# A change to a kernel

A Trainium2 kernel in Tile. Each change is traced through the code before it is run; then its result is given, and at the end why.

## The inputs

From the reference program:

~~~python
D_MODEL = 1024
BATCH = 1
SEQ = 1024
DEPTH = 1
N_Q_HEADS = 8
N_KV_HEADS = 2
HEAD_DIM = 64
Q_GROUP = N_Q_HEADS // N_KV_HEADS
ATTN_WIDTH = N_Q_HEADS * HEAD_DIM
KV_WIDTH = N_KV_HEADS * HEAD_DIM
WINDOW = 128
BLOCK = 128
N_BUCKETS = 32
MAX_DISTANCE = 128
NEG_INF = -1e30
SSM_WIDTH = D_MODEL // 2
SSM_GROUP = 16
SSM_GROUPS = SSM_WIDTH // SSM_GROUP
SSM_STATE = 64
DT_MIN = 1e-3
DT_MAX = 1e-1
N_BRANCHES = 2
D_FF = 4 * D_MODEL
IN_WIDTH = ATTN_WIDTH + 2 * KV_WIDTH + SSM_WIDTH + N_BRANCHES * D_MODEL
SPLITS = (ATTN_WIDTH, ATTN_WIDTH + KV_WIDTH, ATTN_WIDTH + 2 * KV_WIDTH,
          ATTN_WIDTH + 2 * KV_WIDTH + SSM_WIDTH, ATTN_WIDTH + 2 * KV_WIDTH + SSM_WIDTH + D_MODEL)
RMS_EPS = 1e-6
kernel_name = "hybrid_swa_sink_s5_gated_block"
_drawn_inputs = setup_inputs
def setup_inputs(seed: int = 0) -> dict:
    key = jax.random.key(seed)
    ks = jax.random.split(key, 24)
    f32 = jnp.float32
    nrm = lambda k, shape, scale: jax.random.normal(k, shape, f32) * scale
    n_idx = jnp.arange(SSM_STATE, dtype=f32)
    return {
        "x": jax.random.normal(ks[0], (BATCH, SEQ, D_MODEL), f32),
        "norm_mix_pre": 1.0 + nrm(ks[1], (DEPTH, D_MODEL), 0.05),
        "norm_mix_post": 1.0 + nrm(ks[2], (DEPTH, D_MODEL), 0.05),
        "norm_mlp_pre": 1.0 + nrm(ks[3], (DEPTH, D_MODEL), 0.05),
        "norm_mlp_post": 1.0 + nrm(ks[4], (DEPTH, D_MODEL), 0.05),
        "w_in": nrm(ks[5], (DEPTH, D_MODEL, IN_WIDTH), D_MODEL ** -0.5),
        "rel_bias": nrm(ks[6], (N_BUCKETS, N_Q_HEADS), 0.5),
        "sinks": nrm(ks[7], (DEPTH, N_Q_HEADS), 0.5),
        "lam_re": -0.5 + nrm(ks[8], (DEPTH, SSM_GROUPS, SSM_STATE), 0.02),
        "lam_im": math.pi * n_idx + nrm(ks[9], (DEPTH, SSM_GROUPS, SSM_STATE), 0.02),
        "log_dt": jax.random.uniform(ks[10], (DEPTH, SSM_GROUPS), f32,
                                     math.log(DT_MIN), math.log(DT_MAX)),
        "b_re": nrm(ks[11], (DEPTH, SSM_GROUPS, SSM_STATE, SSM_GROUP), SSM_GROUP ** -0.5),
        "b_im": nrm(ks[12], (DEPTH, SSM_GROUPS, SSM_STATE, SSM_GROUP), SSM_GROUP ** -0.5),
        "c_re": nrm(ks[13], (DEPTH, SSM_GROUPS, SSM_GROUP, SSM_STATE), SSM_STATE ** -0.5),
        "c_im": nrm(ks[14], (DEPTH, SSM_GROUPS, SSM_GROUP, SSM_STATE), SSM_STATE ** -0.5),
        "d_skip": nrm(ks[15], (DEPTH, SSM_WIDTH), 1.0),
        "w_glu": nrm(ks[16], (DEPTH, SSM_WIDTH, SSM_WIDTH), SSM_WIDTH ** -0.5),
        "w_attn_branch": nrm(ks[17], (DEPTH, ATTN_WIDTH, D_MODEL), ATTN_WIDTH ** -0.5),
        "w_ssm_branch": nrm(ks[18], (DEPTH, SSM_WIDTH, D_MODEL), SSM_WIDTH ** -0.5),
        "w_out": nrm(ks[19], (DEPTH, D_MODEL, D_MODEL), D_MODEL ** -0.5),
        "w_ff_in": nrm(ks[20], (DEPTH, D_MODEL, D_FF), D_MODEL ** -0.5),
        "w_ff_out": nrm(ks[21], (DEPTH, D_FF, D_MODEL), D_FF ** -0.5),
    }
def setup_inputs(seed=0):
    import zlib
    import numpy as np
    out = dict(_drawn_inputs(seed))
    spreads = {}
    factors = {'sinks': 23.348, 'lam_re': 64.0, 'b_re': 2.729, 'b_im': 2.8, 'c_re': 2.741, 'c_im': 2.772}
    for name, (base, spread) in spreads.items():
        noise = np.random.default_rng([zlib.crc32(name.encode()), seed]).standard_normal(out[name].shape)
        drawn = base * np.exp(spread * noise) if base else spread * noise
        out[name] = __import__('jax').numpy.asarray(drawn.astype(out[name].dtype))
    for name, factor in factors.items():
        out[name] = (out[name] * factor).astype(out[name].dtype)
    return out
~~~

## The kernel

This version passes the check below. Parts that the changes do not touch are left out, as marked.

~~~python
import itertools
import math
from contextlib import ExitStack
import concourse.bass as bass
from concourse import mybir
from concourse.masks import make_identity
F32 = mybir.dt.float32
F32R = mybir.dt.float32r
I32 = mybir.dt.int32
BF16 = mybir.dt.bfloat16
AF = mybir.ActivationFunctionType
ALU = mybir.AluOpType
D = 1024
L = 1024
P = 128
NH, NKV, DH, G = 8, 2, 64, 4
NBK = 32
SW = 512
EPS = 1e-6
C_Q, C_K, C_U, C_GA, C_GS = 0, 512, 768, 1280, 2304
NC = 16
TWO_PI = (6.28125, 1.9350051879882812e-3, 3.0199159795074593e-07)
W_OUT_PASSES = ((0, 1, 2), (3, 4, 5), (6, 7))
GELU_C = math.sqrt(2.0 / math.pi)
class Recorder:
    def __init__(self, ops, eng):
        self.ops, self.eng = ops, eng
    def __getattr__(self, name):
        return lambda *a, **k: self.ops.append(lambda: getattr(self.eng, name)(*a, **k))
class WeightQueue:
    RAW, HL = 2, 3
    def __init__(self, blk, raws):
        self.blk = blk
        self.raws = raws
        self.loaded = []
        self.n_load = 0
        self.in_use = 0
        self.ready = []
        self.pending = []
        self.live = 0
        self.ready_ring = 0
        self.halves = []
    def load(self, n=RAW):
        while self.in_use < n and self.n_load < len(self.raws):
            src, shape, own = self.raws[self.n_load]
            raw = self.blk.rawp.tile([P, 2048], F32, tag="raw", name="raw")
            n_pieces = src.shape[1] // 1024
            if self.n_load < 2:
# ... lines 49 to 51 left out
                self.load_half()
            else:
                self.blk.nc.sync.dma_start(out=raw[:, 0:n_pieces * 1024], in_=src)
            self.loaded.append((raw, [(i, shape, own[i]) for i in range(n_pieces)]))
            self.n_load += 1
            self.in_use += 1
    def load_half(self):
        out, src = self.halves.pop(0)
        self.blk.nc.sync.dma_start(out=out, in_=src)
    def pump(self, n=99):
        self.flush()
        while self.loaded and n:
            n -= 1
            raw, pieces = self.loaded[0]
            i, shape, own = pieces[0]
            if not own and self.live + self.ready_ring >= self.HL:
                break
            pieces.pop(0)
            last = not pieces
            if last:
                self.loaded.pop(0)
            src = raw[:, i * 1024:(i + 1) * 1024]
            if len(shape) == 2:
                src = src.rearrange("p (k c) -> p k c", k=shape[0])
            piece, lo = self.blk.split_w(src, shape, own)
            self.ready.append((piece, not own))
            self.ready_ring += not own
            self.pending.append((lo, last))
    def flush(self):
        for lo, last in self.pending:
            lo()
            self.in_use -= last
        self.pending = []
        self.load()
    def get(self):
        if not self.ready:
            self.pump()
        self.flush()
        piece, ring = self.ready.pop(0)
        self.live += ring
        self.ready_ring -= ring
        return piece
    def done(self, n=1):
        self.live -= n
class Block:
    def __init__(self, ctx, tc, I, out):
        self.tc, self.nc, self.I, self.out = tc, tc.nc, I, out
        pool = lambda name, bufs, **kw: ctx.enter_context(tc.tile_pool(name=name, bufs=bufs, **kw))
# ... lines 100 to 104 left out
        self.rawp = pool("raw", 2)
        self.hlp = pool("hl", 3)
        self.sm = pool("sm", 3)
        self.psp = pool("ps", 8, space=bass.MemoryType.PSUM)
        self.dram = pool("dram", 1, space=bass.MemoryType.DRAM)
        self.side = []
        self.credit = 0
        self.lo_eng = None
        self.wq = WeightQueue(self, self.weights())
    def big(self, shape, dt=F32R):
        return self.b16.tile([P] + shape, dt, tag="b16", name="b16")
    def r(self, shape, dt=F32):
        return self.r8.tile([P] + shape, dt, tag="r8", name="r8")
    def t(self, shape, dt=F32):
        return self.t2.tile([P] + shape, dt, tag="t2", name="t2")
    def small(self, n, name):
        return self.sm.tile([P, n], F32, tag=name, name=name)
    def q(self, shape, dt=F32):
        return self.r4.tile([P] + shape, dt, tag="r4", name="r4")
    def ps(self):
        return self.psp.tile([P, 512], F32, tag="ps", name="ps")
    def split_w(self, src, shape, own=None):
        nc = self.nc
        if own:
            hi, lo = own(shape)
        else:
            hi = self.hlp.tile([P] + shape, F32R, tag="hi", name="hi")
            lo = self.hlp.tile([P] + shape, F32R, tag="lo", name="lo")
        nc.scalar.activation(out=hi, in_=src, func=AF.Copy)
        eng = self.lo_eng or nc.vector
        return (hi, lo), lambda: eng.tensor_tensor(out=lo, in0=src, in1=hi.bitcast(F32), op=ALU.subtract)
    def split(self, src, hi, lo, scale=None, eng=None):
        nc = self.nc
        if scale is None:
            nc.scalar.activation(out=hi, in_=src, func=AF.Copy)
            (eng or nc.vector).tensor_tensor(out=lo, in0=src, in1=hi.bitcast(F32), op=ALU.subtract)
        else:
            nc.scalar.activation(out=hi, in_=src, func=AF.Copy, scale=scale)
            nc.vector.scalar_tensor_tensor(out=lo, in0=src, scalar=scale, in1=hi.bitcast(F32),
                                           op0=ALU.mult, op1=ALU.subtract)
    def mm3(self, ps, terms, first=True, last=True):
        n = len(terms)
        for i, ((ah, al), (bh, bl)) in enumerate(terms):
            self.nc.tensor.matmul(ps, lhsT=ah, rhs=bh, start=first and i == 0, stop=False)
            self.nc.tensor.matmul(ps, lhsT=ah, rhs=bl, start=False, stop=False)
            self.nc.tensor.matmul(ps, lhsT=al, rhs=bh, start=False, stop=last and i == n - 1)
    def tick(self, n=1):
        self.credit = min(self.credit, 0) + n
        while self.credit > 0 and self.side:
            try:
                cost = next(self.side[0])
                if cost == "wait":
                    return
                self.credit -= cost
            except StopIteration:
                self.side.pop(0)
    def drain(self):
        while self.side:
            self.tick()
    def weights(self):
        I = self.I
        col, row, half = [8, P], [D], [G, 256]
        none = (None, None)
        def keep(pool, which):
            def own(shape):
                both = pool([2] + shape, F32R)
                return both[:, 0], both[:, 1]
            return tuple(own if i in which else None for i in range(2))
        win = lambda i: (I["win"][i], col, none)
        out = [win(i) for i in range(5)]
        for dp in range(4):
            out += [(I["wab"][dp], half, none), win(5 + dp)]
        out += [win(9 + dp) for dp in range(4)]
        out.append((I["wglu"], half, none))
        for h in range(2):
            out += [(I["wsb"][i], half, none) for i in range(2)]
        for _ in W_OUT_PASSES:
            out += [(I["wout"][k], row, none) for k in range(4)]
        ff1 = lambda c, own=none: (I["ff1"][c], col, own)
        ff2 = lambda c, own=none: (I["ff2"][c], row, own)
        out += [ff1(0), ff1(1, keep(self.big, (1,))), ff2(0)]
        for c in range(1, NC - 1):
            out += [ff1(c + 1), ff2(c)]
        return out + [ff2(NC - 1, keep(self.r, (0, 1)))]
    def consts(self):
        nc, c = self.nc, self.const
        self.ident = c.tile([P, P], F32, name="ident")
        make_identity(nc, self.ident)
        warm = self.small(1, "warm")
        nc.vector.memset(warm, 1.0)
        nc.scalar.activation(out=warm, in_=warm, func=AF.Sqrt)
        self.ones = c.tile([P, P], F32, name="ones")
        nc.gpsimd.memset(self.ones, 1.0)
        self.gn = c.tile([P, 20], F32, name="gn")
        self.sink, self.dsk = self.gn[:, 8:16], self.gn[:, 16:20]
    def square(self, src, acc):
        junk = self.t([D], BF16)
        self.nc.scalar.activation(out=junk, in_=src, func=AF.Square, accum_out=acc)
    def rstds(self, ss, n):
        nc = self.nc
        ms, s0, r0, e, r1 = (self.small(3, a)[:, 0:n] for a in ("ms", "s0", "r0", "e", "r1"))
        nc.vector.tensor_scalar(out=ms, in0=ss[:, 0:n], scalar1=1.0 / D, scalar2=EPS, op0=ALU.mult, op1=ALU.add)
        nc.scalar.activation(out=s0, in_=ms, func=AF.Sqrt)
        nc.vector.reciprocal(out=r0, in_=s0)
        nc.vector.tensor_tensor(out=e, in0=r0, in1=r0, op=ALU.mult)
        nc.vector.tensor_tensor(out=e, in0=e, in1=ms, op=ALU.mult)
        nc.vector.tensor_scalar(out=e, in0=e, scalar1=-0.5, scalar2=1.5, op0=ALU.mult, op1=ALU.add)
        nc.vector.tensor_tensor(out=r1, in0=r0, in1=e, op=ALU.mult)
        return r1
    def to_T(self, src, hi, lo, o):
        for b in range(2):
            ps = self.ps()
            for k in range(4):
                self.nc.tensor.transpose(ps[:, k * P:(k + 1) * P], src[:, (4 * b + k) * P:(4 * b + k + 1) * P], self.ident)
            v = ps.rearrange("p (k t) -> p k t", k=4)
            self.split(v, hi[:, 4 * b:4 * b + 4, o:o + P], lo[:, 4 * b:4 * b + 4, o:o + P])
    def x_load(self, q):
        nc, I = self.nc, self.I
        x, xt = self.r([2, D]), self.r([8, 256])
        for a in range(2):
            nc.sync.dma_start(out=x[:, a], in_=I["x"][0, q * 256 + a * P:q * 256 + a * P + P])
            if q == 0 and a == 0:
                nc.sync.dma_start(out=self.gn, in_=I["gn"])
        if q == 0:
            nc.sync.dma_start(out=xt[:, 0:4], in_=I["xt"][q, :, 0:4])
            self.wq.load(1)
            self.wq.load_half()
            nc.sync.dma_start(out=xt[:, 4:8], in_=I["xt"][q, :, 4:8])
        else:
            nc.sync.dma_start(out=xt, in_=I["xt"][q])
        self.xq[q] = x, xt
    def x_stats(self, q):
        ss = self.small(2, "ssq")
        for a in range(2):
            self.square(self.xq[q][0][:, a], ss[:, a:a + 1])
        r = self.rstds(ss, 2)
        dg = self.t([2, P])
        for a in range(2):
            self.nc.vector.tensor_scalar(out=dg[:, a], in0=self.ident, scalar1=r[:, a:a + 1], scalar2=None, op0=ALU.mult)
        self.xdiag[q] = dg
    def x_scale(self, q):
        nc = self.nc
        ps = self.ps()
        nc.tensor.matmul(ps[:, 0:256], lhsT=self.ones, rhs=self.xdiag[q].rearrange("p a t -> p (a t)"), start=True, stop=True)
        xt = self.xq[q][1]
        hi, lo = self.hT[q // 2]
        ts = slice(q % 2 * 256, q % 2 * 256 + 256)
        late = None
        for b in range(4):
            ks = slice(2 * b, 2 * b + 2)
            for k in range(2 * b, 2 * b + 2):
                nc.vector.scalar_tensor_tensor(out=xt[:, k], in0=xt[:, k], scalar=self.gn[:, k:k + 1], in1=ps[:, 0:256], op0=ALU.mult, op1=ALU.mult)
            nc.scalar.activation(out=hi[:, ks, ts], in_=xt[:, ks], func=AF.Copy)
            if late:
                late()
            late = lambda ks=ks: nc.vector.tensor_tensor(out=lo[:, ks, ts], in0=xt[:, ks], in1=hi[:, ks, ts].bitcast(F32), op=ALU.subtract)
        late()
    def proj(self, piece, h, x=None):
        gen = self.proj_halves(piece, h, x)
        for ps in gen:
            pass
        return ps
    def proj_halves(self, piece, h, x=None):
        ps = self.ps()
        wh, wl = piece
        xh, xl = (x or self.hT)[h]
        for kk in range(2):
            self.mm3(ps, [((wh[:, k, :], wl[:, k, :]), (xh[:, k, :], xl[:, k, :])) for k in range(4 * kk, 4 * kk + 4)],
                     kk == 0, kk == 1)
            if kk == 0:
                self.wq.flush()
            yield ps
    def q_evac(self, ps, g, h):
        qh, ql = self.qa
        sl = slice(4 * h, 4 * h + 4)
        self.split(ps.rearrange("p (n t) -> p n t", n=4), qh[:, sl, g, :], ql[:, sl, g, :], scale=DH ** -0.5)
    def k_evac(self, ps, h):
        sl = slice(512 * h, 512 * h + 512)
        self.split(ps, self.kT[:, 0, sl], self.kT[:, 1, sl])
    def v_evac(self, vt, h):
        nc = self.nc
        pt = self.ps()
        for b in range(4):
            nc.tensor.transpose(pt[:, b * P:(b + 1) * P], vt[:, b * P:(b + 1) * P], self.ident)
        pv = pt.rearrange("p (b c) -> p b c", b=4)
        self.split(pv, self.v[:, 0, 4 * h:4 * h + 4, :], self.v[:, 1, 4 * h:4 * h + 4, :])
    def qkv(self):
        nc = self.nc
        self.lo_eng = self.nc.gpsimd
        self.xq, self.xdiag = {}, {}
        self.hT = [(self.big([8, 512]), self.big([8, 512])) for _ in range(2)]
        self.x_load(0)
        self.wq.load()
        self.x_load(1)
        self.wq.load_half()
        self.x_load(2)
        self.small_loads()
        self.x_stats(0)
        self.wq.pump(2)
        self.x_scale(0)
        self.x_load(3)
        self.wq.pump(1)
        self.x_stats(1)
        self.qa = (self.big([8, G, P]), self.big([8, G, P]))
        pieces = [self.wq.get() for _ in range(3)]
        bias = self.bias_setup()
        even = [(g, k, p) for k in range(8) for g in range(3) for p in range(2)]
        head = [(0, 0, 0), (1, 0, 0), (0, 1, 0), (1, 1, 0)]
        for k in range(2, 8):
            head += [(0, k, 0), (1, k, 0), (0, k - 2, 1)]
        head += [(0, 6, 1), (0, 7, 1)] + [(1, k, 1) for k in range(8)] + [(2, k, p) for p in range(2) for k in range(8)]
        for qt in range(4):
            h = qt // 2
            if qt % 2 == 0:
                ps = [self.ps() for _ in range(3)]
            ts = slice(qt % 2 * 256, qt % 2 * 256 + 256)
            xh, xl = self.hT[h]
            seq = even if qt else head
            for n, (g, k, p) in enumerate(seq):
                wh, wl = pieces[g]
                o = ps[g][:, ts]
                first = not any(e[0] == g for e in seq[:n])
                last = not any(e[0] == g for e in seq[n + 1:])
                if p:
                    nc.tensor.matmul(o, lhsT=wl[:, k], rhs=xh[:, k, ts], start=first, stop=last)
                else:
                    nc.tensor.matmul(o, lhsT=wh[:, k], rhs=xh[:, k, ts], start=first, stop=False)
                    nc.tensor.matmul(o, lhsT=wh[:, k], rhs=xl[:, k, ts], start=False, stop=last)
                if n == (28 if qt else 39) and qt + 1 < 4:
                    self.x_scale(qt + 1)
                    if qt + 2 < 4:
                        self.x_stats(qt + 2)
            if qt == 3:
                self.lo_eng = None
            if qt % 2:
                for g in range(3):
                    self.q_evac(ps[g], g, h)
                    if h:
                        self.wq.done()
                        self.wq.pump()
            if qt:
                next(bias)
        piece = self.wq.get()
        for h in range(2):
            ps = self.proj(piece, h)
            if h:
                self.wq.done()
                self.wq.pump()
            self.q_evac(ps, 3, h)
        self.kT = self.r([2, L], F32R)
        piece = self.wq.get()
        for h in range(2):
            ps = self.proj(piece, h)
            if h:
                self.wq.done()
                self.wq.pump()
            self.k_evac(ps, h)
        next(bias, None)
        piece = self.wq.get()
        vt = []
        for h in range(2):
            vt.append(self.t([512]))
            ps = self.proj(piece, h)
            if h:
                self.wq.done()
                self.wq.pump()
            self.nc.scalar.activation(out=vt[h], in_=ps, func=AF.Copy)
        self.v = self.r([2, 8, P], F32R)
        for h in range(2):
            self.v_evac(vt[h], h)
    def small_loads(self):
        ro = self.t([P + NH])[0:NBK]
        self.oh, self.rb = ro[:, 0:P], ro[:, P:P + NH]
        self.nc.sync.dma_start(out=ro, in_=self.I["ohrb"])
    def table_loads(self):
        self.tabA, self.tabB = self.r([2048]), self.r([2048])
        self.nc.sync.dma_start(out=self.tabA[:, 0:1072], in_=self.I["ssm"])
    def bias_setup(self):
        nc = self.nc
        yield
        ps = self.ps()
        nc.tensor.matmul(ps[0:NH, 0:P], lhsT=self.rb, rhs=self.oh, start=True, stop=True)
        vec = self.t([3, P])[0:NH]
        nc.vector.memset(vec, -1e30)
        nc.vector.tensor_copy(vec[:, 1, :], ps[0:NH, 0:P])
        self.nsink = self.const.tile([P, NH], F32, name="nsink")
        nc.vector.tensor_scalar(out=self.nsink, in0=self.sink, scalar1=-1.0, scalar2=None, op0=ALU.mult)
        yield
        w = 3 * P - 1
        vd = self.dram.tile([NH, P, w], F32, name="vecd")
        vec = vec.rearrange("h a j -> h (a j)")[:, 0:w]
        nc.sync.dma_start(out=vd, in_=vec.unsqueeze(1).to_broadcast([NH, P, w]))
        yield
        self.bias = self.r([NH, 256])
        nc.sync.dma_start(
            out=self.bias,
            in_=bass.AP(vd.tensor, vd.offset + P - 1, [[w - 1, P], [P * w, NH], [1, 256]]),
        )
    def a_scores(self, n, kv, st):
        nc = self.nc
        qh, ql = self.qa
        kk, k0, b0 = (256, (n - 1) * P, 0) if n else (P, 0, P)
        S, mx = st["S"], st["mx"]
        pr = slice(kv * DH, kv * DH + DH)
        for gp in range(2):
            ps = self.ps().rearrange("p (g s) -> p g s", g=2)
            for gi in range(2):
                g = gp * 2 + gi
                h = kv * G + g
                self.mm3(ps[:, gi, 0:kk], [((qh[pr, n, g, :], ql[pr, n, g, :]),
                                            (self.kT[pr, 0, k0:k0 + kk], self.kT[pr, 1, k0:k0 + kk]))])
            for gi in range(2):
                h = kv * G + gp * 2 + gi
                nc.vector.tensor_tensor_reduce(
                    out=S[:, h, 0:kk], in0=ps[:, gi, 0:kk], in1=self.bias[:, h, b0:256],
                    op0=ALU.add, op1=ALU.max, scale=1.0, scalar=-3.0e38, accum_out=mx[:, h:h + 1])
    def a_softmax(self, n, kv, st):
        nc = self.nc
        kk = 256 if n else P
        S = st["S"]
        hs = slice(kv * G, kv * G + G)
        nm, rs, es, rd = (self.small(G, a) for a in ("nm", "rs", "es", "rd"))
        nc.vector.scalar_tensor_tensor(out=nm, in0=st["mx"][:, hs], scalar=-1.0, in1=self.nsink[:, hs], op0=ALU.mult, op1=ALU.min)
        nc.vector.tensor_tensor(out=es, in0=self.sink[:, hs], in1=nm, op=ALU.add)
        for g in range(G):
            h = kv * G + g
            nc.scalar.activation(out=S[:, h, 0:kk], in_=S[:, h, 0:kk], func=AF.Exp,
                                 bias=nm[:, g:g + 1], accum_out=rs[:, g:g + 1])
        nc.scalar.activation(out=es, in_=es, func=AF.Exp)
        nc.vector.tensor_tensor(out=rs, in0=rs, in1=es, op=ALU.add)
        nc.vector.reciprocal(out=rd, in_=rs)
        nc.gpsimd.tensor_tensor(out=S[:, hs, 0:kk], in0=S[:, hs, 0:kk],
                                in1=rd.unsqueeze(2).to_broadcast([P, G, kk]), op=ALU.mult)
    def a_trans(self, n, kv, st):
        for c in range(2 if n else 1):
            PT = self.q([2, 512], F32R)
            st["PT", kv, c] = PT
            ps = self.ps()
            for g in range(G):
                self.nc.tensor.transpose(ps[:, g * P:(g + 1) * P], st["S"][:, kv * G + g, c * P:(c + 1) * P], self.ident)
            self.split(ps, PT[:, 0, :], PT[:, 1, :])
    def a_pv(self, n, kv, st):
        qh, ql = self.qa
        nch = 2 if n else 1
        po = self.ps()
        kb = n - nch + 1
        PT = [st["PT", kv, c] for c in range(nch)]
        self.mm3(po, [((self.v[:, 0, kb + c, :], self.v[:, 1, kb + c, :]),
                       (PT[c][:, 0, :], PT[c][:, 1, :])) for c in range(nch)])
        pr = slice(kv * DH, kv * DH + DH)
        pv = po.rearrange("p (g t) -> p g t", g=G)
        self.split(pv[pr], qh[pr, n, :, :], ql[pr, n, :, :])
    def attention(self, filler):
        def fill(n):
            for _ in range(n):
                next(filler, None)
        prev = None
        for n in range(9):
            st = {}
            if n < 8:
                st = {"S": self.r([NH, 256]), "mx": self.small(NH, "mx")}
                self.a_scores(n, 0, st)
            if prev:
                self.a_trans(n - 1, 0, prev)
            if n < 8:
                self.a_softmax(n, 0, st)
            fill(1)
            if n < 8:
                self.a_scores(n, 1, st)
            if prev:
                self.a_pv(n - 1, 0, prev)
                self.a_trans(n - 1, 1, prev)
            if n < 8:
                self.a_softmax(n, 1, st)
            fill(1 if n else 2)
            if prev:
                self.a_pv(n - 1, 1, prev)
            prev = st
    def cmul(self, eng, o_re, o_im, a, b, tmp):
        tt = eng.tensor_tensor
        (ar, ai), (br, bi) = a, b
        if o_re is not None:
            tt(out=o_re, in0=ar, in1=br, op=ALU.mult)
            tt(out=tmp[0], in0=ai, in1=bi, op=ALU.mult)
        if o_im is not None:
            tt(out=o_im, in0=ar, in1=bi, op=ALU.mult)
            tt(out=tmp[1], in0=ai, in1=br, op=ALU.mult)
        if o_re is not None:
            tt(out=o_re, in0=o_re, in1=tmp[0], op=ALU.subtract)
        if o_im is not None:
            tt(out=o_im, in0=o_im, in1=tmp[1], op=ALU.add)
    def dexp(self, v, x, new):
        n, r, p = new(), new(), new()
        ni = self.const.tile([P, 16], I32, name="ssm_i")
        v.tensor_scalar(out=x, in0=x, scalar1=-87.0, scalar2=88.5, op0=ALU.max, op1=ALU.min)
        v.tensor_scalar(out=n, in0=x, scalar1=1.4426950408889634, scalar2=12582912.0, op0=ALU.mult, op1=ALU.add)
        v.tensor_scalar(out=n, in0=n, scalar1=-12582912.0, scalar2=None, op0=ALU.add)
        v.scalar_tensor_tensor(out=r, in0=n, scalar=-0.693359375, in1=x, op0=ALU.mult, op1=ALU.add)
        v.scalar_tensor_tensor(out=r, in0=n, scalar=2.12194440e-4, in1=r, op0=ALU.mult, op1=ALU.add)
        v.tensor_scalar(out=p, in0=r, scalar1=1.0 / 5040, scalar2=None, op0=ALU.mult)
        for k in (720, 120, 24, 6, 2):
            v.scalar_tensor_tensor(out=p, in0=p, scalar=1.0 / k, in1=r, op0=ALU.add, op1=ALU.mult)
        v.scalar_tensor_tensor(out=p, in0=p, scalar=1.0, in1=r, op0=ALU.add, op1=ALU.mult)
        v.tensor_scalar(out=p, in0=p, scalar1=1.0, scalar2=None, op0=ALU.add)
        v.tensor_scalar(out=ni, in0=n, scalar1=127.0, scalar2=8388608.0, op0=ALU.add, op1=ALU.mult)
        v.tensor_tensor(out=p, in0=p, in1=ni.bitcast(F32), op=ALU.mult)
        return p
    def ssm_tables(self):
        nc = self.nc
        ops = []
        v, act = Recorder(ops, nc.vector), Recorder(ops, nc.scalar)
        def play(cost=1):
            for op in ops:
                op()
                yield cost
            ops.clear()
        A, B = self.tabA, self.tabB
        at = [1328]
        def new(n=16):
            at[0] += n
            return A[:, at[0] - n:at[0]]
        four = lambda v: v.rearrange("p (c q e) -> p c q e", c=v.shape[1] // 256, q=16)
        self.GW = self.const.tile([P, 3, 11, 16], F32, name="GW")
        lam, BC, CC = A[:, 0:48], four(A[:, 48:560]), four(A[:, 560:1328])
        PW = B[:, 0:288].rearrange("p (c t q) -> p c t q", c=2, t=9)
        BB, tb = four(B[:, 288:800]), four(B[:, 800:1312])
        BD = [v_.rearrange("p (q e) -> p q e", q=16) for v_ in (B[:, 800:1312], A[:, 48:560])]
        lr, li = lam[:, 0:16], lam[:, 16:32]
        dt = self.dexp(v, lam[:, 32:48], new)
        th, ld = new(), new()
        v.tensor_tensor(out=ld, in0=lr, in1=dt, op=ALU.mult)
        v.tensor_tensor(out=th, in0=li, in1=dt, op=ALU.mult)
        yield from play()
        mag = self.dexp(v, ld, new)
        ops1 = list(ops)
        ops.clear()
        n = new()
        v.tensor_scalar(out=n, in0=th, scalar1=1.0 / (2 * math.pi), scalar2=12582912.0, op0=ALU.mult, op1=ALU.add)
        v.tensor_scalar(out=n, in0=n, scalar1=-12582912.0, scalar2=None, op0=ALU.add)
        for c in TWO_PI:
            v.scalar_tensor_tensor(out=th, in0=n, scalar=-c, in1=th, op0=ALU.mult, op1=ALU.add)
        v.tensor_scalar(out=th, in0=th, scalar1=-3.1415925, scalar2=3.1415925, op0=ALU.max, op1=ALU.min)
        sc = new(32)
# ... lines 548 to 579 left out
        v.tensor_tensor(out=fi, in0=fi, in1=den, op=ALU.mult)
        fb = lambda a: a.unsqueeze(2).to_broadcast([P, 16, 16])
        self.cmul(v, BB[:, 0], BB[:, 1], (fb(fr), fb(fi)), (BC[:, 0], BC[:, 1]), (tb[:, 0], tb[:, 1]))
        tmp = new(128).rearrange("p (c t q) -> p c t q", c=2, q=16)
        bc = lambda a, m: a.to_broadcast([P, m, 16])
        def powers(r_, i_, frm, k, to, m):
            k, s_, d = slice(k, k + 1), slice(frm, frm + m), slice(to, to + m)
            self.cmul(v, r_[:, d], i_[:, d], (bc(r_[:, k], m), bc(i_[:, k], m)), (r_[:, s_], i_[:, s_]), (tmp[:, 0, 0:m], tmp[:, 1, 0:m]))
# ... lines 588 to 591 left out
        self.w1d = self.dram.tile([2, P, 2, 8, P], F32, name="w1d")
        pw4 = lambda c, q0, nq, t0, nt: PW[:, c, t0:t0 + nt, q0:q0 + nq].rearrange("p t q -> p q t").unsqueeze(3).to_broadcast([P, nq, nt, 16])
        bb = lambda c: BB[:, c].unsqueeze(2).to_broadcast([P, 16, 8, 16])
        a = (pw4(0, 0, 16, 0, 8), pw4(1, 0, 16, 0, 8))
        T_ = [self.r([16, 8, 16]) for _ in range(2)]
        Vs = [self.r([16, 8, 16]) for _ in range(2)]
        self.cmul(nc.gpsimd, Vs[0], None, a, (bb(0), bb(1)), (T_[0], T_[0]))
        half = lambda v_, i: v_[:, 8 * i:8 * i + 8]
        for i in range(2):
            self.cmul(v, None, half(Vs[1], i), [half(x, i) for x in a], (half(bb(0), i), half(bb(1), i)), (None, half(T_[1], i)))
# ... lines 602 to 617 left out
        dg = self.const.tile([P, 16], F32, name="dg")
        v.tensor_reduce(out=dg, in_=self.ident.rearrange("p (b e) -> p e b", e=16), axis=mybir.AxisListType.X, op=ALU.add)
        yield from play()
        self.kd = self.dram.tile([SW, 240], F32, name="kd")
        self.qd = self.dram.tile([2, 2, DH, 8, 2, P], F32, name="qd")
        T_ = B[:, 1312:1888].rearrange("p (q t e) -> p q t e", q=4, t=9)
        def kernel_part(q4, Q):
            ps = self.ps()
            for q in range(4):
                o = ps[32 * q:32 * q + 32, 0:P]
                for ri in range(2):
                    nc.tensor.matmul(o, lhsT=BD[ri][:, 4 * q4 + q, :], rhs=Q[ri][:, q, 0:8, :].rearrange("p t d -> p (t d)"),
                                     start=ri == 0, stop=ri == 1, tile_position=(0, 32 * q))
            return ps
        def kernel_out(q4, ps):
            ks = self.t([240])
            kv = ks[:, 112:240]
            nc.gpsimd.memset(ks[:, 0:112], 0.0)
            nc.vector.tensor_copy(kv, ps[:, 0:P])
            nc.vector.scalar_tensor_tensor(out=kv[:, 0:16], in0=dg, scalar=self.dsk[:, q4:q4 + 1], in1=kv[:, 0:16], op0=ALU.mult, op1=ALU.add)
            nc.sync.dma_start(out=self.kd[P * q4:P * q4 + P], in_=ks)
        def v_trans(ri, hf):
            pss = []
            for b in range(2):
                ps = self.ps()
                for k in range(4):
                    nc.tensor.transpose(ps[:, k * P:(k + 1) * P], Vs[ri][:, 8 * hf + 4 * b + k].rearrange("p t c -> p (t c)"), self.ident)
                pss.append(ps)
            return pss
        def v_out(ri, hf, pss):
            W = self.r([8, P])
            for b in range(2):
                nc.scalar.activation(out=W[:, 4 * b:4 * b + 4, :], in_=pss[b].rearrange("p (k s) -> p k s", k=4), func=AF.Copy)
            nc.sync.dma_start(out=self.w1d[hf, :, ri], in_=W)
        for q4 in range(4):
            q0 = 4 * q4
            a = (pw4(0, q0, 4, 0, 9), pw4(1, q0, 4, 0, 9))
            cc = lambda c: CC[:, c, q0:q0 + 4].unsqueeze(2).to_broadcast([P, 4, 9, 16])
            Q = [self.q([4, 9, 16]) for _ in range(2)]
            self.cmul(v, Q[0], None, a, (cc(0), cc(1)), (T_, T_))
# ... lines 658 to 671 left out
    def u_proj(self):
        nc = self.nc
        self.ud = self.dram.tile([SW, 8, P], F32, name="ud")
        for cp in range(2):
            ut = self.r([2, 8, P])
            for ci in range(2):
                piece = self.wq.get()
                for h in range(2):
                    for i, ps in enumerate(self.proj_halves(piece, h)):
                        if i == 1:
                            if h:
                                self.wq.done()
                                self.wq.pump()
                            nc.scalar.activation(out=ut[:, ci, :, 64 * h:64 * h + 64], in_=ps.rearrange("p (k j) -> p j k", j=8), func=AF.Copy)
                            if h:
# ... lines 687 to 689 left out
    def ssm(self):
# ... lines 691 to 693 left out
        self.zd = self.dram.tile([SW, 8, P], F32, name="zd")
        def load1(hf):
            xT[hf], W1[hf] = self.r([16, P]), self.r([2, 8, P])
            nc.sync.dma_start(out=W1[hf], in_=self.w1d[hf])
            udv = self.ud[256 * hf:256 * hf + 256].rearrange("(g c) j k -> j c g k", c=16)
            for j in range(8):
                nc.sync.dma_start(out=xT[hf][(7 - j) * 16:(8 - j) * 16], in_=udv[j])
        def load2(hf):
            T[hf], Q[hf] = self.r([16, P]), self.r([16, P])
            nc.sync.dma_start(out=Q[hf], in_=self.qd[hf].rearrange("c s q a t -> (c s) (q a) t"))
            kd = self.kd[256 * hf:256 * hf + 256]
            for r in range(8):
                src = bass.AP(kd.tensor, kd.offset + 16 * r, [[240, 16], [16 * 240, 16], [1, P]])
                nc.sync.dma_start(out=T[hf][r * 16:(r + 1) * 16], in_=src)
        def inputs(hf):
            F[hf] = self.r([2, 8, P])
            nc.gpsimd.memset(F[hf][:, :, :, 0:1], 0.0)
            for ri in range(2):
                for qb in range(2):
                    ps = self.ps().rearrange("p (q k) -> p q k", q=4)
                    for q in range(4):
                        for a in range(2):
                            nc.tensor.matmul(ps[a * DH:a * DH + DH, q, :], lhsT=W1[hf][:, ri, qb * 4 + q, a * DH:a * DH + DH],
                                             rhs=xT[hf][:, 2 * (qb * 4 + q) + a, :], start=True, stop=True)
                    nc.scalar.activation(out=F[hf][:, ri, qb * 4:qb * 4 + 4, 1:P], in_=ps[:, :, 0:P - 1], func=AF.Copy)
        tmp = self.q([2, 2, 256])
        def macc(hf, dst, src, i, n):
            v = nc.gpsimd if hf else nc.vector
            qs = slice(8 * hf, 8 * hf + 8)
            g = lambda c: self.GW[:, c, i, qs].unsqueeze(2).to_broadcast([P, 8, n])
            gb = self.GW[:, 0, i, qs].unsqueeze(1).unsqueeze(3).to_broadcast([P, 2, 8, n])
            t1, t2 = (tmp[:, hf, a, 0:16 * n].rearrange("p (c q n) -> p c q n", c=2, q=8) for a in range(2))
            v.tensor_tensor(out=t1, in0=src, in1=gb, op=ALU.mult)
            v.tensor_tensor(out=t2[:, 0], in0=src[:, 1], in1=g(2), op=ALU.mult)
            v.tensor_tensor(out=t2[:, 1], in0=src[:, 0], in1=g(1), op=ALU.mult)
            v.tensor_tensor(out=t1, in0=t1, in1=t2, op=ALU.add)
            v.tensor_tensor(out=dst, in0=dst, in1=t1, op=ALU.add)
        def scan(hf):
            Fv = F[hf].rearrange("p c q (a b) -> p c q a b", b=8)
            for b in range(1, 8):
                macc(hf, Fv[:, :, :, :, b], Fv[:, :, :, :, b - 1], 0, 16)
                yield "wait"
            for j, i in ((1, 7), (2, 8), (4, 9), (8, 10)):
                macc(hf, Fv[:, :, :, j:16, 7], Fv[:, :, :, 0:16 - j, 7], i, 16 - j)
                yield "wait"
            for b in range(7):
                macc(hf, Fv[:, :, :, 1:16, b], Fv[:, :, :, 0:15, 7], b, 15)
                yield "wait"
        def stack(hf):
            for ri in range(2):
                t1 = tmp[:, hf].rearrange("p a x -> p (a x)")
                t1 = t1.rearrange("p (q k) -> p q k", q=4)
                qs = slice(4 * ri, 4 * ri + 4)
                eng = nc.gpsimd if hf else nc.vector
                eng.tensor_copy(t1[DH:P], F[hf][0:DH, 1, qs])
                eng.tensor_copy(F[hf][0:DH, 1, qs], F[hf][DH:P, 0, qs])
                eng.tensor_copy(F[hf][DH:P, 0, qs], t1[DH:P])
                yield "wait"
        def outputs(hf):
            for gb in range(4):
# ... lines 754 to 766 left out
                nc.scalar.activation(out=w, in_=w, func=AF.Tanh, scale=GELU_C)
                g4 = lambda a: a.rearrange("p (g k) -> p g k", g=4)
                v.scalar_tensor_tensor(out=zt[:, gb % 2:8:2, :], in0=g4(w), scalar=1.0, in1=g4(ps), op0=ALU.add, op1=ALU.mult)
                yield "wait"
# ... lines 771 to 777 left out
        for _ in range(4):
# ... lines 779 to 783 left out
        for step in (scan(1), stack(1)):
            for _ in step:
                pass
        for _ in scan(0):
            yield 8
# ... lines 789 to 792 left out
        for _ in range(5):
            yield "wait"
        yield from outputs(1)
    def stage1(self):
        nc = self.nc
        self.md = self.dram.tile([D, L], F32, name="md")
        qh, ql = self.qa
        for dp in range(4):
            ab = self.wq.get()
            for di in range(2):
                d = dp * 2 + di
                piece = self.wq.get()
                for h in range(2):
# ... lines 806 to 809 left out
                    if h:
                        self.wq.done()
                        self.wq.pump()
                    pa = self.ps()
                    cs = slice(di * P, di * P + P)
# ... lines 815 to 818 left out
                    if (di, h) == (1, 1):
                        self.wq.done()
                        self.wq.pump()
                    nc.vector.tensor_tensor(out=sg, in0=sg, in1=pa, op=ALU.mult)
                    nc.sync.dma_start(out=self.md[d * P:(d + 1) * P, 512 * h:512 * h + 512], in_=sg)
    def glu(self):
# ... lines 825 to 837 left out
        for mp in range(2):
            wh, wl = self.wq.get()
            for mi in range(2):
                m = mp * 2 + mi
                cs = slice(mi * P, mi * P + P)
                for h in range(2):
                    ks = slice(64 * h, 64 * h + 64)
                    part = lambda z: z.rearrange("p (i k) -> p i k", i=8)[:, :, ks]
                    ps = self.ps()
                    self.mm3(ps, [((wh[:, k, cs], wl[:, k, cs]), (part(zh[k // 2][:, k % 2]), part(zl[k // 2][:, k % 2]))) for k in range(4)])
                    if (mi, h) == (1, 1):
                        self.wq.done()
                        self.wq.pump()
                    sg = self.t([8, 64])
                    nc.scalar.activation(out=sg, in_=ps.rearrange("p (i k) -> p i k", i=8), func=AF.Sigmoid, scale=0.5)
# ... lines 853 to 855 left out
    def gates(self):
        self.sig = [self.big([8, 512], F32) for _ in range(2)]
        for d in range(8):
            piece = self.wq.get()
            for h in range(2):
                for ps in self.proj_halves(piece, h):
                    yield d * 2 + h
                if h:
                    self.wq.done()
                    self.wq.pump()
                self.nc.scalar.activation(out=self.sig[h][:, d], in_=ps, func=AF.Sigmoid)
    def stage2(self):
# ... lines 868 to 874 left out
        for h in range(2):
# ... lines 876 to 879 left out
            for dp in range(4):
                sb = self.wq.get()
                for di in range(2):
# ... lines 883 to 893 left out
                    if di:
                        self.wq.done()
                        self.wq.pump()
        self.split(*late)
    def mix_norm(self, jobs, add):
# ... lines 899 to 903 left out
        def residual(j):
            o = jobs[j][1]
            nc.vector.scalar_tensor_tensor(out=o, in0=o, scalar=r[:, j:j + 1], in1=self.g1, op0=ALU.mult, op1=ALU.mult)
            add.tensor_tensor(out=xx[j], in0=xx[j], in1=o, op=ALU.add)
        def second(j):
            t, o, _ = jobs[j]
            self.square(xx[j], s2[:, j:j + 1])
            nc.gpsimd.tensor_tensor(out=o, in0=xx[j], in1=self.g2, op=ALU.mult)
            nc.sync.dma_start(out=self.x1d[t * P:t * P + P], in_=xx[j])
        for j, (t, o, _) in enumerate(jobs):
# ... lines 914 to 932 left out
        for j, (t, o, _) in enumerate(jobs):
            nc.vector.tensor_scalar(out=o, in0=o, scalar1=r[:, j:j + 1], scalar2=None, op0=ALU.mult)
        yield
        for t, o, _ in jobs:
            self.to_T(o, *self.h2[t // 4], t % 4 * P)
            yield
    def mix_out(self):
        nc, I = self.nc, self.I
# ... lines 941 to 943 left out
        self.x1d = self.dram.tile([L, D], F32, name="x1d")
# ... lines 945 to 948 left out
        for ip, tiles in enumerate(W_OUT_PASSES):
            acc = [[self.ps() for _ in range(2)] for _ in tiles]
            for k in range(8):
                wh, wl = self.wq.get()
                for t, ac in zip(tiles, acc):
# ... lines 954 to 956 left out
                    for c in range(2):
# ... lines 958 to 960 left out
                        nc.tensor.matmul(ac[c], lhsT=b, rhs=wh[:, cs], start=False, stop=k == 7)
                for gen in beside[ip - 1][k] if ip else ():
                    next(norms[gen], None)
                self.wq.done()
                self.wq.pump()
            if ip == 1:
                for _ in norms[0]:
                    pass
                self.h2.append((self.big([8, 512]), self.big([8, 512])))
            job = []
            for i, t in enumerate(tiles):
# ... lines 972 to 974 left out
                if t in starts:
                    n, add, steps = starts[t]
                    norms.append(self.mix_norm(job[-n:], add))
                    for _ in range(steps):
                        next(norms[-1])
        self.norms = norms[2:]
    def mlp(self):
        nc, I = self.nc, self.I
        acc = None
        hid = {}
        def ff1_group(piece, c, m, h):
            ff1_evac(self.proj(piece, h, self.h2), c, m, h)
        def ff1_evac(ps, c, m, h):
            rl = self.t([512])
            nc.scalar.activation(out=rl, in_=ps, func=AF.Relu)
            nc.vector.tensor_tensor(out=rl, in0=rl, in1=rl, op=ALU.mult)
            sl = slice(h * 512, h * 512 + 512)
            self.split(rl, hid[c][0][:, m, sl], hid[c][1][:, m, sl])
        def new_hid(c):
            hid[c] = (self.r([2, L], F32R), self.r([2, L], F32R))
        def ff1(c):
            new_hid(c)
            for m in range(2):
                piece = self.wq.get()
                for h in range(2):
                    ff1_group(piece, c, m, h)
                self.wq.done()
                self.wq.pump()
        def ff2(cs, ws, t, n):
            ts = slice(t * P, t * P + P)
            ns = slice(n * 512, n * 512 + 512)
            ps = self.ps()
            self.mm3(ps, [((hid[c][0][:, k, ts], hid[c][1][:, k, ts]), (ws[c][k][0][:, ns], ws[c][k][1][:, ns]))
                          for c in cs for k in range(2)])
            return ps
# ... lines 1010 to 1013 left out
        for i in range(4):
# ... lines 1015 to 1017 left out
            for half, p in enumerate(self.proj_halves(first[i], 0, self.h2)):
                if half or i == 3:
                    for gen in beside[i][half * (i == 3)::2 if i == 3 else 1]:
                        next(gen, None)
            ps.append(p)
            for e in evacs[i]:
                ff1_evac(ps[e], *divmod(e, 2), 0)
        for i in range(4):
            c, m = divmod(i, 2)
            ff1_group(first[i], c, m, 1)
            if i < 3:
                self.wq.done()
            self.wq.pump()
        for c in range(NC - 2):
            if c:
# ... lines 1033 to 1036 left out
            for t in range(8):
                for n in range(2):
                    ps = ff2([c], ws, t, n)
                    a = acc[t // 4][:, t % 4, n * 512:(n + 1) * 512]
                    if c == 0:
                        nc.scalar.activation(out=a, in_=ps, func=AF.Copy)
                    else:
                        nc.vector.tensor_tensor(out=a, in0=a, in1=ps, op=ALU.add)
            self.wq.done(2)
            self.wq.pump()
            del hid[c]
        ff1(NC - 1)
        self.mlp_tail(acc, ff2)
    def mlp_tail(self, acc, ff2):
        nc, I = self.nc, self.I
# ... lines 1052 to 1059 left out
        def finish(t, ss):
            a, xx = acc[t // 4][:, t % 4, :], x1[t // 4][:, t % 4, :]
            nc.vector.tensor_tensor(out=ss[:, 0:1], in0=ss[:, 0:1], in1=ss[:, 1:2], op=ALU.add)
            r = self.rstds(ss, 1)
            for cs in ((slice(0, 512), slice(512, D)) if t == 7 else (slice(0, D),)):
                nc.vector.scalar_tensor_tensor(out=a[:, cs], in0=a[:, cs], scalar=r, in1=g[:, cs], op0=ALU.mult, op1=ALU.mult)
                nc.vector.tensor_tensor(out=xx[:, cs], in0=xx[:, cs], in1=a[:, cs], op=ALU.add)
                nc.sync.dma_start(out=self.out[0, t * P:(t + 1) * P, cs], in_=xx[:, cs])
        prev = None
        for t in range(8):
            a = acc[t // 4][:, t % 4, :]
            ss = self.small(2, "ss2")
            for n in range(2):
                ps = ff2(cs, ws, t, n)
                if prev and n == 0:
                    finish(*prev)
                an = a[:, n * 512:(n + 1) * 512]
# ... lines 1077 to 1081 left out
    def run(self):
        with self.tc.manual_schedule():
# ... lines 1084 to 1092 left out
            for i, g in enumerate(self.gates()):
                self.tick(10)
                if i == 26:
                    self.drain()
                    next(glu)
                if i == 28:
                    next(glu)
            for _ in glu:
                pass
            self.stage2()
            self.mix_out()
            self.mlp()
def bucket_onehot():
    import numpy as np
    d = np.arange(P)
    half = NBK // 2
    large = half + (np.log(np.maximum(d, 1).astype(np.float32) / half) / math.log(128 / half) * (NBK - half)).astype(np.int32)
    b = np.where(d < half, d, np.minimum(large, NBK - 1))
    oh = np.zeros((NBK, P), np.float32)
    oh[b, P - 1 - d] = 1.0
    return oh
def pack(x, norm_mix_pre, norm_mix_post, norm_mlp_pre, norm_mlp_post, w_in, rel_bias, sinks, lam_re, lam_im, log_dt,
         b_re, b_im, c_re, c_im, d_skip, w_glu, w_attn_branch, w_ssm_branch, w_out, w_ff_in, w_ff_out):
    import numpy as np
    win, wab = np.asarray(w_in)[0], np.asarray(w_attn_branch)[0]
    xT = np.asarray(x)[0].T
    def cols(w):
        n = w.shape[1] // 256
        return w.reshape(8, P, n, 2, P).transpose(2, 1, 3, 0, 4).reshape(n, P, 2048)
    def cols4(w):
        n = w.shape[1] // 512
        return w.reshape(4, P, n, 2, 256).transpose(2, 1, 3, 0, 4).reshape(n, P, 2048)
    def rows(w):
        n = w.shape[0] // 256
        return w.reshape(n, 2, P, D).transpose(0, 2, 1, 3).reshape(n, P, 2048)
    q = win[:, C_Q:C_K].reshape(8, P, 2, 2, 2, DH).transpose(3, 1, 4, 0, 2, 5).reshape(2, P, 2048)
    state = lambda v: np.asarray(v)[0].reshape(16, 2, DH, -1).transpose(1, 2, 0, 3).reshape(P, -1)
    c_state = lambda v: np.asarray(v)[0].reshape(16, 2, 16, DH).transpose(1, 3, 0, 2).reshape(P, -1)
    dt = np.repeat(np.asarray(log_dt).reshape(16, 2).T, DH, axis=0)
    return {
# ... lines 1133 to 1137 left out
        "ssm": np.concatenate([state(lam_re), state(lam_im), dt, state(b_re), state(b_im), c_state(c_re), c_state(c_im)], axis=1),
        "win": np.concatenate([q, cols(win[:, C_K:])]),
        "wab": wab.reshape(2, G, DH, 4, 256).transpose(3, 0, 2, 1, 4).reshape(4, P, 1024),
        "wglu": cols4(np.asarray(w_glu)[0])[0],
# ... lines 1142 to 1149 left out
def kernel(**inputs):
# ... lines 1151 to 1155 left out
    arrays, I = {}, {}
    for name, a in pack(**inputs).items():
        a = _np.ascontiguousarray(a)
        arrays[f"in_{name}_dram"] = a
        I[name] = nc.dram_tensor(f"in_{name}_dram", a.shape, mybir.dt.from_np(a.dtype), kind="ExternalInput").ap()
    out = nc.dram_tensor("out_0_dram", (1, L, D), F32, kind="ExternalOutput").ap()
# ... lines 1162 to 1167 left out
~~~

## The check

Each version is built for the chip and then run in the instruction-level simulator with its race detector on. The run must end, and the outputs must be finite and agree with the reference within bounds. A version can fail by a data race, a semaphore race, a deadlock, NaN or inf, wrong values, a read of memory that it has not written, or a refusal by the build. The simulator fills memory that was never written with NaN and refuses most reads of bytes that still belong to an earlier tile. Tile gives a tile its slot at its first write; tiles of one tag take their slots in the order in which the code first writes them, while other ready work may be reordered; a deadlock over slots is found when the kernel is built. The race detector takes semaphore waits and drains, with what follows from them, as order. Queue order serves between TensorE's matmuls and transposes, except in the row-tile case below; on another engine it does not order a compute instruction's write after an earlier compute instruction's read, whatever the distance. It also counts as data races, when nothing orders them, two engines on one PSUM bank and 32-partition quadrant, reads included; two matmuls from different row tiles of one tiling mode into one bank and quadrant; and two Pool instructions in which different Q7 cores both read or both write the same 16 partitions, the cores being counted from each operand's start partition. A wait on an engine's compute instruction covers its earlier compute instructions. Most reads of SBUF or PSUM bytes last written under another tensor's name are refused, padding included.

## Change 1, to the kernel above

~~~diff
--- before.py
+++ after.py
@@ -170,7 +170,7 @@
                 both = pool([2] + shape, F32R)
                 return both[:, 0], both[:, 1]
             return tuple(own if i in which else None for i in range(2))
-        win = lambda i: (I["win"][i], col, none)
+        win = lambda i: (I["win"][i], col, keep(self.r, (1,)) if i == 1 else none)
         out = [win(i) for i in range(5)]
         for dp in range(4):
             out += [(I["wab"][dp], half, none), win(5 + dp)]
@@ -237,12 +237,15 @@
         ss = self.small(2, "ssq")
         for a in range(2):
             self.square(self.xq[q][0][:, a], ss[:, a:a + 1])
+            if a == 0:
+                yield
+        yield
         r = self.rstds(ss, 2)
         dg = self.t([2, P])
         for a in range(2):
             self.nc.vector.tensor_scalar(out=dg[:, a], in0=self.ident, scalar1=r[:, a:a + 1], scalar2=None, op0=ALU.mult)
         self.xdiag[q] = dg
-    def x_scale(self, q):
+    def x_scale(self, q, stats=()):
         nc = self.nc
         ps = self.ps()
         nc.tensor.matmul(ps[:, 0:256], lhsT=self.ones, rhs=self.xdiag[q].rearrange("p a t -> p (a t)"), start=True, stop=True)
@@ -258,7 +261,11 @@
             if late:
                 late()
             late = lambda ks=ks: nc.vector.tensor_tensor(out=lo[:, ks, ts], in0=xt[:, ks], in1=hi[:, ks, ts].bitcast(F32), op=ALU.subtract)
+            if b:
+                next(stats, None) if stats else None
         late()
+        for _ in stats:
+            pass
     def proj(self, piece, h, x=None):
         gen = self.proj_halves(piece, h, x)
         for ps in gen:
@@ -299,12 +306,14 @@
         self.wq.load_half()
         self.x_load(2)
         self.small_loads()
-        self.x_stats(0)
+        for _ in self.x_stats(0):
+            pass
         self.wq.pump(2)
         self.x_scale(0)
         self.x_load(3)
         self.wq.pump(1)
-        self.x_stats(1)
+        for _ in self.x_stats(1):
+            pass
         self.qa = (self.big([8, G, P]), self.big([8, G, P]))
         pieces = [self.wq.get() for _ in range(3)]
         bias = self.bias_setup()
@@ -330,10 +339,8 @@
                 else:
                     nc.tensor.matmul(o, lhsT=wh[:, k], rhs=xh[:, k, ts], start=first, stop=False)
                     nc.tensor.matmul(o, lhsT=wh[:, k], rhs=xl[:, k, ts], start=False, stop=last)
-                if n == (28 if qt else 39) and qt + 1 < 4:
-                    self.x_scale(qt + 1)
-                    if qt + 2 < 4:
-                        self.x_stats(qt + 2)
+                if n == 39 and qt + 1 < 4:
+                    self.x_scale(qt + 1, self.x_stats(qt + 2) if qt + 2 < 4 else ())
             if qt == 3:
                 self.lo_eng = None
             if qt % 2:
@@ -344,6 +351,8 @@
                         self.wq.pump()
             if qt:
                 next(bias)
+            if qt == 2:
+                self.wq.pump()
         piece = self.wq.get()
         for h in range(2):
             ps = self.proj(piece, h)
@@ -370,8 +379,8 @@
                 self.wq.pump()
             self.nc.scalar.activation(out=vt[h], in_=ps, func=AF.Copy)
         self.v = self.r([2, 8, P], F32R)
-        for h in range(2):
-            self.v_evac(vt[h], h)
+        self.v_evac(vt[0], 0)
+        self.v_late = vt[1]
     def small_loads(self):
         ro = self.t([P + NH])[0:NBK]
         self.oh, self.rb = ro[:, 0:P], ro[:, P:P + NH]
@@ -476,7 +485,10 @@
                 self.a_trans(n - 1, 1, prev)
             if n < 8:
                 self.a_softmax(n, 1, st)
-            fill(1 if n else 2)
+            if n == 0:
+                fill(1)
+                self.v_evac(self.v_late, 1)
+            fill(1)
             if prev:
                 self.a_pv(n - 1, 1, prev)
             prev = st
~~~

### Trace

1. The hunks in order.
 - `win(1)` gets `keep(self.r, (1,))`: its second piece (weight piece 3, q group 3) moves from the `hi`/`lo` ring to one r8 tile of [2, 8, 128] F32R.
 - `x_stats` becomes a generator with two yields (tags `ssq`, `t2`).
 - `x_scale` takes `stats`, steps it at b = 1, 2, 3 and runs it out at the end.
 - In `qkv`, two calls of `x_stats` become loops, the trigger becomes n == 39 for all qt, and a `self.wq.pump()` is added after `next(bias)` at qt == 2.
 - `v_evac(vt[1], 1)` moves to `attention`, n == 0, between two fills; `vt[1]` is held as `self.v_late`.

2. Does the generator form lose any statistics? `x_stats(0)` and `x_stats(1)` are looped to the end. `x_scale(1, x_stats(2))` steps b = 1 (square a = 0), b = 2 (square a = 1), b = 3 (rstds and diag, then StopIteration caught by the default None). `for _ in stats` finishes the rest. `self.xdiag[2]` is thus set in qt 0 and read in qt 1. At qt 2 `stats` is `()`, which is falsy, so `next` is not called, and looping over `()` is harmless. Closed.

3. Is n == 39 reached? `even` has 8·3·2 = 48 entries. `head` has 4 + 18 + 2 + 8 + 16 = 48. `x_scale(qt+1)` comes before the first matmul of qt+1 either way. Closed.

4. Is `v` written before it is read? `a_pv(n-1, ...)` first runs at n = 1 and reads blocks 0 on; `v_evac(self.v_late, 1)` is at n = 0 and writes blocks 4 to 7. That order in the program is sound. The cost is that TensorE now has transposes of `vt[1]` inside the attention, and `vt[1]` comes from a ScalarE copy after V's h = 1 pump.

5. Queue accounting for the own piece. `pump` appends `(piece, not own)`; `get` does `self.live += ring`. An own piece therefore adds 0 to `live`. `done()` subtracts 1, own piece or not. Who calls `done` for piece 3? After the qt loop: `piece = self.wq.get()`, `ps = self.proj(piece, h)`, `if h: self.wq.done(); self.wq.pump()`. The diff leaves this as it was. The existing own ff1 piece is treated otherwise in `mlp`: `if i < 3: self.wq.done()`. So does the count go wrong here? Run it.

6. Start of `qkv`: `pump(2)` makes pieces 0, 1; `pump(1)` flushes, loads raw 2 and makes piece 2. Three `get` calls: live 3, ready_ring 0. At qt 2 the new `pump` takes piece 3: own is set, so no break; it goes to r8. Piece 4 is not own, 3 + 0 >= 3, break.

7. At qt 3: g = 0: `done` live 2, flush frees raw 1 and loads raw 3, piece 4 made, ready_ring 1. g = 1: live 1, piece 5, ready_ring 2. g = 2: live 0, piece 6, ready_ring 3. Ready is [3, 4, 5, 6]; the ring's three slots hold 4, 5, 6. This is exactly full.

8. `get` returns piece 3 with live 0. At h = 1 `done` gives live −1. `pump` tests −1 + 3 = 2 >= 3, false, and makes piece 7 while pieces 4, 5, 6 are all unread. `hlp` has `bufs` 3, so the ScalarE write `hi` of piece 7 must wait for a release, which is after the K matmuls. Do those need ScalarE work behind it? K reads `hT` and piece 4, both complete; PSUM has spare banks (q3 h1, K h0, K h1 held of eight). This first excess stalls only. No deadlock at this place.

9. The offset stays. K: get live 0, ready_ring 3; `done` −1; piece 8 waits for piece 5, the V matmuls, which again need only `hT`. V: `done`, `pump` makes piece 9 in the slot of a piece in {6, 7, 8}, all of which belong to `u_proj`. ScalarE's order is then: hi of piece 9, copy of `vt[1]`, v_evac(0), the attention's Exp and splits. Nothing behind piece 9 runs on ScalarE until `u_proj` ends with piece 6.

10. Where does `u_proj` run? The middle of `run` is left out, so take each placement.
 - After the attention: TensorE's `a_trans` waits for the Exp, which is behind piece 9's hi, which waits for piece 6's matmuls behind the attention on TensorE. A cycle.
 - As the attention's filler: two fills precede the `vt[1]` transposes. If they do not finish both halves of piece 6, the transposes wait on the `vt[1]` copy behind piece 9: a cycle. If they do, this point passes.
 - Before the attention: piece 6 is used at once and this point passes. The later pieces have to be followed.

11. Follow the queue through u's pieces 6 to 9. Each `done` returns live to −1, and the pumps make wab0, win5a, win5b and, at the fourth, wab1 (raw 7 has been loaded by the flush of win5b's predecessor chain). Correction of wording: raw 6's last piece is win5b; raw 7 is loaded once wab0's own raw 5 was flushed. At piece 9's `done`, the ring holds wab0, win5a, win5b, all unread, and −1 + 3 < 3 + 0 admits wab1's hi write.

12. wab1's hi waits for a stage1 piece to be released, the earliest being win5a. In `stage1`, between win5a's h = 0 and h = 1 projections, TensorE does `pa` from `qh, ql` (exact lines left out), and before win5a's h = 1 projection it runs the attention's rest. With `u_proj` before the attention, every ScalarE Exp is behind wab1's hi and `a_trans` waits on it. With `u_proj` as filler, whatever attention follows the last filler step needs ScalarE: `a_trans` needs Exp, `a_pv` needs the PT split. TensorE keeps its matmul order, and ScalarE is strict FIFO by the Trainium skill's PSUM and TensorE pages (PSUM Partial Sum Buffer, engine queues). The wait therefore closes on itself: ScalarE on the slot, the slot on stage1's matmuls, these behind attention matmuls that wait on ScalarE.

13. Could reordering save it? `run` is under `self.tc.manual_schedule()`, so the code's order is the queue order as far as the lines show. A different treatment there is the remaining doubt.

14. Other places. r8's bufs are in left-out lines; piece 3's tile is 8 KiB, the pool's own tile size, first written at qt 2 and read by q3 only. Its lo on GpSimd has SBUF operands, legal, and the flush at g = 0 emits it before the `get`. The raw counts balance: `in_use` falls once per last piece.

15. Weighing. The data moved into r8 is well formed and the statistics are sound. The unmatched `done` leaves `live` one too low for good, and the three-slot ring is asked for a fourth live piece ahead of work that ScalarE itself must feed. The forecast is a slot deadlock, found when the kernel is built.

Verdict before the run: it deadlocks (chance of passing: 10 in 100).

### Result

The version deadlocked.

~~~text
DeadlockException: Deadlock detected!
Tile hi_807 (needed by I-809, InstActivation from kernel.py::133) is waiting for a slot of tag 'hi' (without tag= or offset=, a tile's tag is its name) of pool 'hl' (bufs=3); all of that tag's slots are held by hi_627, hi_685, hi_746.
Tile raw_856 (needed by I-857, InstDMACopy from kernel.py::54) is waiting for a slot of tag 'raw' (without tag= or offset=, a tile's tag is its name) of pool 'raw' (bufs=2); all of that tag's slots are held by raw_625, raw_692.
If the tiles on a line above must be live at the same time, raise bufs= for their tag or give some of them another tag.
  line 1174, in kernel: with _tile.TileContext(nc) as tc:
~~~

## Trying a fix

Step 9 found it: `hi_807` is piece 9, asked for at V's `pump`, and `hi_627`, `hi_685`, `hi_746` are pieces 6, 7, 8, unread. `raw_856` waits behind it. The unmatched `done` for own piece 3 must go; every other printed `done` matches.

~~~diff
--- before.py
+++ after.py
@@ -358,5 +358,4 @@
             ps = self.proj(piece, h)
             if h:
-                self.wq.done()
                 self.wq.pump()
             self.q_evac(ps, 3, h)
~~~

At piece 3's `pump` the test is 0 + 3 >= 3, so nothing is admitted. K's `done` admits piece 7, V's admits piece 8, and piece 9 waits until the first u piece is done, as before the change. What remains is the longer life of `vt[1]` in t2 and the extra r8 tile, whose `bufs` are on left-out lines. The printed uses around them look bounded, so passing is likely. Chance of passing: 87 in 100.

The patched version passed the check.

The run confirms that the unmatched `done` was the fault; the patched version was not run on a chip. The patch cures it: `live` stays at 0 over piece 3, so the ring is never asked for a fourth unread piece. It gives up no part of the change, and the `pump` it keeps admits nothing there. Reading the tiles as pieces 6 to 9 is very likely rather than printed. No other place needs mending.

## Why change 1 failed

The deciding rule is the code's own: `get` adds to `live` only for a ring piece, so only a ring piece may be followed by `done`. Otherwise the guard in `pump` admits more pieces than `hlp` has slots. ScalarE then stalls on a slot whose release likely stands behind attention work that needs ScalarE; the filler's lines are left out. In the first kernel piece 3 was a ring piece, so its `done` was matched.

On a chip. The build stops while the instructions are being ordered, so no program exists and nothing reaches a chip.

The trace in hindsight. The forecast was right. Steps 5, 8 and 9 decided it, and they hold. The message very likely settles the doubt of step 10: the stop fits piece 9, so the branch in which `u_proj` uses piece 6 at once did not occur. Steps 11 and 12, with `wab1` as the blocked piece, followed a branch the build did not reach. Steps 10 and 12 rested on left-out lines. The doubt in step 13, whether reordering would save it, is settled too: it did not. The patched version passed, so the moved `v_evac` and the generator form brought no second fault that the check finds.

To carry over. When a weight piece is moved out of a counted ring into its own tile, look for the `done` paired with its `get` and rerun the guard with real counts up to the first piece that waits on later work.
